# A change to a kernel

A Trainium2 kernel in Tile. Each change is traced through the code before it is run; then its result is given, and at the end why.

## The inputs

From the reference program:

~~~python
D_MODEL = 1024
BATCH = 1
SEQ = 256
DEPTH = 2
N_A_LAYERS = DEPTH // 2
N_B_LAYERS = DEPTH - N_A_LAYERS
CHUNK = 128
A_EXPAND = 2
A_WIDTH = A_EXPAND * D_MODEL
A_GROUPS = 16
A_GROUP_DIM = A_WIDTH // A_GROUPS
HEAD_DIM = 64
N_Q_HEADS = D_MODEL // HEAD_DIM
N_KV_HEADS = max(1, N_Q_HEADS // 8)
Q_PER_KV = N_Q_HEADS // N_KV_HEADS
B_WIDTH = N_Q_HEADS * HEAD_DIM
KV_WIDTH = N_KV_HEADS * HEAD_DIM
WINDOW = 128
ROPE_THETA = 10000.0
EPS = 1e-5
N_MIXERS = 2
N_RET_LAYERS = (DEPTH + 1) // 2
N_MLA_LAYERS = DEPTH // 2
DN_ALPHA = (2.0 * DEPTH) ** 0.25
DN_BETA = (8.0 * DEPTH) ** -0.25
LN_EPS = 1e-5
ROPE_BASE = 10000.0
RET_HEADS = 4
RET_DK = D_MODEL // RET_HEADS
RET_DV = 2 * RET_DK
RET_HK = RET_HEADS * RET_DK
RET_HV = RET_HEADS * RET_DV
RET_IN = 2 * RET_HK + 2 * RET_HV
RET_CHUNK = 128
MLA_HEADS = 8
MLA_NOPE = 128
MLA_ROPE = 64
MLA_VDIM = 128
MLA_Q_RANK = 384
MLA_KV_RANK = 256
MLA_IN = MLA_Q_RANK + MLA_KV_RANK + MLA_ROPE
MLA_QBLOCK = 128
PEER_HEADS = 8
def setup_inputs(seed=0):
    out = dict(first_inputs(seed))
    for name, value in second_inputs(seed + 1).items():
        if name != "x":
            out[name + "_2"] = value
    return out
def setup_inputs(seed=0):
    import zlib
    import numpy as np
    out = dict(_drawn_inputs(seed))
    spreads = {}
    factors = {'a_norm_g': 5.345,
     'a_ln_g': 8.0,
     'a_ln_b': 8.0,
     'a_bs': 8.0,
     'kv_norm_g': 8.0,
     'b_kv': 4.573,
     'b_norm_g': 8.0,
     'b_bq': 8.0,
     'b_sinks': 3.894,
     'ret_gn_g_2': 8.0,
     'ret_gn_b_2': 8.0,
     'mla_q_norm_2': 8.0,
     'mla_kv_norm_2': 8.0,
     'peer_u_2': 2.94}
    for name, (base, spread) in spreads.items():
        noise = np.random.default_rng([zlib.crc32(name.encode()), seed]).standard_normal(out[name].shape)
        drawn = base * np.exp(spread * noise) if base else spread * noise
        out[name] = __import__('jax').numpy.asarray(drawn.astype(out[name].dtype))
    for name, factor in factors.items():
        out[name] = (out[name] * factor).astype(out[name].dtype)
    return out
~~~

## The kernel

This version passes the check below.

~~~python
import math
from contextlib import ExitStack
import numpy as np
import concourse.bass as bass
import concourse.tile as tile
from concourse import mybir
from concourse._compat import with_exitstack
F32 = mybir.dt.float32
F32R = mybir.dt.float32r
F16 = mybir.dt.float16
I32 = mybir.dt.int32
U32 = mybir.dt.uint32
AF = mybir.ActivationFunctionType
ALU = mybir.AluOpType
AX = mybir.AxisListType
D = 1024
KB = 8
EPS = 1e-5
ALPHA = 4.0 ** 0.25
NEG = -3.0e38
NCAND = [16 // (a + 1) for a in range(16)]
NC50 = sum(NCAND)
AHEAD = 300
NSPLIT = 5
U1 = 16
U2 = 64
PASSES = ((0, 64, 64, 7), (64, 64, 62, 7))
NT = 8
GSCALE = 2.0 ** 15
class Net:
    def __init__(s, ctx, tc, aps):
        s.ctx, s.tc, s.nc, s.d = ctx, tc, tc.nc, aps
        nc = s.nc
        s.cp = ctx.enter_context(tc.tile_pool(name="consts", bufs=1))
        s.wps = [ctx.enter_context(tc.tile_pool(name="weights", bufs=2))]
        s.turn = 0
        tc.cur_priority += 2 * AHEAD
        s.sp = ctx.enter_context(tc.tile_pool(name="small", bufs=4))
        s.ps = ctx.enter_context(tc.tile_pool(name="psum", bufs=4, space=bass.MemoryType.PSUM))
        s.xh = s.cp.tile([128, KB, 256], F32R, name="xh")
        s.xl = s.cp.tile([128, KB, 256], F32R, name="xl")
        s.iota = s.cp.tile([128, 128], F32, name="iota")
        nc.gpsimd.iota(s.iota, pattern=[[1, 128]], base=0, channel_multiplier=0,
                       allow_small_or_imprecise_dtypes=True)
        s.ident = s.cp.tile([128, 128], F32, name="ident")
        nc.gpsimd.memset(s.ident, 1.0)
        nc.gpsimd.affine_select(s.ident, s.ident, pattern=[[1, 128]], compare_op=ALU.is_equal, fill=0.0,
                                base=0, channel_multiplier=-1)
        s.eps = s.cp.tile([128, 1], F32, name="eps")
        nc.vector.memset(s.eps, EPS)
        s.al = [s.cp.tile([128, 128], F32R, name=f"al{i}") for i in range(2)]
        with tc.tile_pool(name="pal", bufs=1) as p:
            al = p.tile([128, 128], F32, name="al")
            nc.vector.tensor_scalar(al, s.ident, ALPHA, None, op0=ALU.mult)
            s.split(s.al[0], s.al[1], al)
    def phase(s, es, name):
        s.wps.append(es.enter_context(s.tc.tile_pool(name="w" + name, bufs=2)))
        es.callback(s.wps.pop)
        return es.enter_context(s.tc.tile_pool(name=name, bufs=1))
    def mm(s, tag="mm"):
        p = s.ps.tile([128, 512], F32, name="mm", tag=tag, bufs=4)
        return p
    @staticmethod
    def weave(main, side):
        n = 0
        for j, f in enumerate(main):
            f()
            want = (j + 1) * len(side) // len(main)
            for g in side[n:want]:
                g()
            n = want
    def accs(s):
        return [[s.ps.tile([128, 512], F32, name="acc", tag="acc", bufs=4) for _ in range(2)]
                for _ in range(2)]
    def unit(s, ap, cut=512):
        nc, n = s.nc, ap.shape[-1]
        wp = s.wps[s.turn % len(s.wps)]
        s.turn += 1
        parts = []
        with s.tc.high_priority(AHEAD):
            w = wp.tile([128, 1024], F32, name="w", tag="w", bufs=3)
            nc.sync.dma_start(w[:, :n], ap)
            for c in range(0, n, cut):
                m = min(cut, n - c)
                wh = wp.tile([128, 512], F32R, name="wh", tag="wh", bufs=NSPLIT)
                wl = wp.tile([128, 512], F32R, name="wl", tag="wl", bufs=NSPLIT)
                s.split(wh[:, :m], wl[:, :m], w[:, c:c + m])
                parts.append((wh, wl))
        return [cut, parts]
    @staticmethod
    def cols(w, c0, n):
        cut, parts = w
        hi, lo = parts[c0 // cut]
        c = c0 % cut
        return hi[:, c:c + n], lo[:, c:c + n]
    def split(s, hi, lo, src):
        s.nc.scalar.copy(hi, src)
        s.nc.vector.tensor_tensor(lo, src, hi.bitcast(F32), op=ALU.subtract)
    def mm3(s, out, a, b, start, stop):
        s.nc.tensor.matmul(out, a[0], b[0], start=start, stop=False)
        s.nc.tensor.matmul(out, a[0], b[1], start=False, stop=False)
        s.nc.tensor.matmul(out, a[1], b[0], start=False, stop=stop)
    def bcast(s, pool, ap, n, name, **kw):
        t = pool.tile([128, n], F32, name=name, **kw)
        s.nc.sync.dma_start(t, bass.AP(tensor=ap.tensor, offset=ap.offset, ap=[[0, 128], [1, n]]))
        return t
    def transposes(s, src, n):
        p = s.mm()
        for j in range(n):
            s.nc.tensor.transpose(p[:, j * 128:(j + 1) * 128], src(j), s.ident)
        return p
    def split_t(s, src, xh, xl, nk=KB):
        for tt in range(2):
            s.split_rows(src(tt), tt, xh, xl, nk)
    def split_rows(s, row, tt, xh, xl, nk=KB):
        for k0 in range(0, nk, 4):
            n = min(4, nk - k0)
            p = s.transposes(lambda j: row[:, (k0 + j) * 128:(k0 + j) * 128 + 128], n)
            pv = p[:, :n * 128].rearrange("p (k t) -> p k t", t=128)
            s.split(xh[:, k0:k0 + n, tt * 128:(tt + 1) * 128],
                    xl[:, k0:k0 + n, tt * 128:(tt + 1) * 128], pv)
    def rstd_of(s, ss, scale):
        sd = s.sp.tile([128, 1], F32, name="sd")
        s.nc.scalar.activation(sd, ss, AF.Sqrt, bias=s.eps, scale=scale)
        r = s.sp.tile([128, 1], F32, name="rstd")
        s.nc.vector.reciprocal(r, sd)
        return r
    def rms(s, pool, x):
        trash = pool.tile([128, x.shape[-1]], F32, name="trash", tag="trash", bufs=1)
        ss = s.sp.tile([128, 1], F32, name="ss")
        s.nc.scalar.activation(trash, x, AF.Square, accum_out=ss)
        return s.rstd_of(ss, 1.0 / x.shape[-1])
    def aggregate(s, st):
        mv = s.sp.tile([128, 2], F32, name="bnmv")
        s.nc.vector.bn_aggr(mv, st)
        return mv[:, 0:1], s.rstd_of(mv[:, 1:2], 1.0)
    def moments(s, chunks):
        st = s.sp.tile([128, len(chunks), 6], F32, name="bnst")
        for i, c in enumerate(chunks):
            s.nc.vector.bn_stats(st[:, i, :], c)
        return s.aggregate(st)
    def o1(s, units, n_units, lhs, outs, n=512):
        per = 1024 // n
        nk = n_units * per
        for u in range(n_units):
            s.o1_unit(s.unit(units(u)), u, nk, lhs, outs, n)
    def o1_unit(s, w, u, nk, lhs, outs, n=512):
        per = 1024 // n
        for j in range(per):
            k = u * per + j
            for tt in range(2):
                sl = slice(tt * 128, tt * 128 + 128)
                s.mm3(outs[tt], (lhs[0][:, k, sl], lhs[1][:, k, sl]),
                      s.cols(w, j * n, n), k == 0, k == nk - 1)
    def o2(s, w, j0, nk, rhs, out):
        for k in range(nk):
            s.mm3(out, s.cols(w, (j0 + k) * 128, 128), (rhs[0][:, k, :], rhs[1][:, k, :]), k == 0, k == nk - 1)
    def out_unit(s, acc, w, y, first, last):
        for n in range(2):
            for tt in range(2):
                s.mm3(acc[tt][n], (y[0][:, tt * 128:tt * 128 + 128], y[1][:, tt * 128:tt * 128 + 128]),
                      s.cols(w, n * 512, 512), first, last)
    def rope(s, pool, dst, src, cos, sin, nh, half):
        nc = s.nc
        n = nh * half
        c = cos[:, None, :].to_broadcast([128, nh, half])
        si = sin[:, None, :].to_broadcast([128, nh, half])
        x1, x2 = src[:, :, :half], src[:, :, half:]
        t = [pool.tile([128, 512], F32, name=f"rp{i}", tag=f"rp{i}", bufs=1) for i in range(4)]
        t = [a[:, :n].rearrange("p (h d) -> p h d", d=half) for a in t]
        nc.vector.tensor_tensor(t[0], x1, c, op=ALU.mult)
        nc.vector.tensor_tensor(t[1], x2, si, op=ALU.mult)
        nc.vector.tensor_tensor(t[2], x2, c, op=ALU.mult)
        nc.vector.tensor_tensor(t[3], x1, si, op=ALU.mult)
        nc.vector.tensor_tensor(dst[:, :, :half], t[0], t[1], op=ALU.subtract)
        nc.vector.tensor_tensor(dst[:, :, half:], t[2], t[3], op=ALU.add)
    def skip_path(s, acc):
        for tt in range(2):
            sl = slice(tt * 128, tt * 128 + 128)
            for n in range(2):
                for j in range(4):
                    k = n * 4 + j
                    o = acc[tt][n][:, j * 128:j * 128 + 128]
                    s.nc.tensor.matmul(o, s.xh[:, k, sl], s.al[0], start=j == 0, stop=False)
                    s.nc.tensor.matmul(o, s.xh[:, k, sl], s.al[1], start=False, stop=False)
                    s.nc.tensor.matmul(o, s.xl[:, k, sl], s.al[0], start=False, stop=False)
    def post_ln(s, room, acc, g_ap, b_ap):
        nc = s.nc
        g, b = room[0], room[1]
        for t, ap in ((g, g_ap), (b, b_ap)):
            nc.sync.dma_start(t, bass.AP(tensor=ap.tensor, offset=ap.offset, ap=[[0, 128], [1, D]]))
        for tt in range(2):
            r = room[2 + tt]
            mu, rstd = s.moments(acc[tt])
            for n in range(2):
                c = slice(n * 512, n * 512 + 512)
                nc.vector.scalar_tensor_tensor(r[:, c], acc[tt][n], mu, g[:, c], op0=ALU.subtract, op1=ALU.mult)
                nc.vector.scalar_tensor_tensor(r[:, c], r[:, c], rstd, b[:, c], op0=ALU.mult, op1=ALU.add)
        return room[2:]
    def next_x(s, rows):
        s.split_t(lambda tt: rows[tt], s.xh, s.xl)
    def gmlp(s, h):
        s.h = h
        nc, d = s.nc, s.d
        with ExitStack() as es:
            p = s.phase(es, "pa")
            with s.tc.high_priority():
                for tt in range(2):
                    nc.sync.dma_start(s.h[:, tt, :], d["x"][tt * 128:tt * 128 + 128, :])
                g = s.bcast(p, d["a_norm_g"], D, "ang")
                xn = p.tile([128, 2, D], F32, name="xn")
                for tt in range(2):
                    r = s.rms(p, s.h[:, tt, :])
                    nc.vector.scalar_tensor_tensor(xn[:, tt, :], s.h[:, tt, :], r, g, op0=ALU.mult, op1=ALU.mult)
                s.next_x([xn[:, tt, :] for tt in range(2)])
            X = (s.xh, s.xl)
            v = p.tile([128, 2, 2048], F32, name="v")
            st = p.tile([128, 2, 4, 6], F32, name="vst")
            for c in range(4):
                outs = [s.mm(), s.mm()]
                s.o1(lambda u: d["a_v"][c * 4 + u], 4, X, outs)
                for tt in range(2):
                    nc.scalar.copy(v[:, tt, c * 512:(c + 1) * 512], outs[tt])
                    nc.vector.bn_stats(st[:, tt, c, :], outs[tt])
            lg = s.bcast(p, d["a_ln_g"], 2048, "lg")
            lb = s.bcast(p, d["a_ln_b"], 2048, "lb")
            bs = s.bcast(p, d["a_bs"], 2048, "bs")
            wsT = p.tile([128, 16, 128], F32, name="wsT")
            nc.sync.dma_start(wsT, d["a_wsT"].rearrange("s (g t) -> s g t", t=128))
            nc.gpsimd.affine_select(wsT, wsT, pattern=[[0, 16], [1, 128]], compare_op=ALU.is_ge,
                                    fill=0.0, base=0, channel_multiplier=-1)
            mv = [s.aggregate(st[:, tt]) for tt in range(2)]
            def norm_v(c):
                cc = slice(c * 512, c * 512 + 512)
                for tt in range(2):
                    vt = v[:, tt, cc]
                    nc.vector.scalar_tensor_tensor(vt, vt, mv[tt][0], lg[:, cc], op0=ALU.subtract, op1=ALU.mult)
                    nc.vector.scalar_tensor_tensor(vt, vt, mv[tt][1], lb[:, cc], op0=ALU.mult, op1=ALU.add)
            acc = s.accs()
            def gate(f):
                gp = s.mm()
                s.o2(s.unit(d["a_g"][f]), 0, KB, X, gp[:, :256])
                sg = p.tile([128, 256], F32, name="sg", bufs=2)
                nc.scalar.activation(sg, gp[:, :256], AF.Silu)
                up = s.mm()
                s.o2(s.unit(d["a_u"][f]), 0, KB, X, up[:, :256])
                ug = p.tile([128, 256], F32, name="ug", bufs=3)
                nc.vector.tensor_tensor(ug, up[:, :256], sg, op=ALU.mult)
                return ug
            ys = {}
            def mix(f, ug):
                sv = s.mm()
                for tt in range(2):
                    nc.tensor.matmul(sv[:, tt * 128:tt * 128 + 128], v[:, tt, f * 128:(f + 1) * 128],
                                     wsT[:, f, :], start=True, stop=True)
                y = p.tile([128, 2, 128], F32, name="y", bufs=2)
                nc.vector.tensor_tensor(y, sv[:, :256].rearrange("p (c t) -> p c t", t=128),
                                        bs[:, None, f * 128:(f + 1) * 128].to_broadcast([128, 2, 128]), op=ALU.add)
                y = y.rearrange("p c t -> p (c t)")
                nc.vector.tensor_tensor(y, y, ug, op=ALU.mult)
                yh = p.tile([128, 256], F32R, name="yh", bufs=3)
                yl = p.tile([128, 256], F32R, name="yl", bufs=3)
                s.split(yh, yl, y)
                ys[f] = (yh, yl)
            def out(f):
                s.out_unit(acc, s.unit(d["a_out"][f]), ys.pop(f), f == 0, f == 15)
            norm_v(0)
            ugs = {0: gate(0)}
            for f in range(16):
                if f + 1 < 16:
                    ugs[f + 1] = gate(f + 1)
                if f % 4 == 1 and f < 12:
                    norm_v(f // 4 + 1)
                mix(f, ugs.pop(f))
                if f:
                    out(f - 1)
            out(15)
            s.residual(acc)
    def residual(s, acc, *only):
        for tt in only or range(2):
            for n in range(2):
                hs = s.h[:, tt, n * 512:(n + 1) * 512]
                s.nc.vector.tensor_tensor(hs, hs, acc[tt][n], op=ALU.add)
    def swa(s):
        nc, d = s.nc, s.d
        with ExitStack() as es:
            p = s.phase(es, "pb")
            kg = s.bcast(p, d["kv_norm_g"], D, "kg")
            bg = s.bcast(p, d["b_norm_g"], D, "bg")
            fg = s.bcast(p, d["final_norm_g"], D, "fg")
            bkv = s.bcast(p, d["b_kv"], 256, "bkv")
            bq = s.bcast(p, d["b_bq"], D, "bq")
            sink = s.bcast(p, d["b_sinks"], 16, "sink")
            cs = p.tile([128, 2, 2, 32], F32, name="cs")
            nc.sync.dma_start(cs, d["swa_cs"].rearrange("p (a t f) -> p a t f", a=2, t=2))
            zero = p.tile([128, 512], F32, name="zero")
            nc.gpsimd.memset(zero, 0.0)
            mask = [p.tile([128, 512], F32, name=f"mask{i}") for i in range(2)]
            nc.gpsimd.affine_select(mask[0].rearrange("p (h j) -> p h j", j=128),
                                    zero.rearrange("p (h j) -> p h j", j=128),
                                    pattern=[[0, 4], [-1, 128]], compare_op=ALU.is_ge, fill=NEG, base=0,
                                    channel_multiplier=1)
            m1 = mask[1].rearrange("p (h c j) -> p h c j", h=2, c=2)
            z1 = zero.rearrange("p (h c j) -> p h c j", h=2, c=2)
            nc.gpsimd.affine_select(m1[:, :, 0, :], z1[:, :, 0, :], pattern=[[0, 2], [1, 128]],
                                    compare_op=ALU.is_gt, fill=NEG, base=0, channel_multiplier=-1)
            nc.gpsimd.affine_select(m1[:, :, 1, :], z1[:, :, 1, :], pattern=[[0, 2], [-1, 128]],
                                    compare_op=ALU.is_ge, fill=NEG, base=0, channel_multiplier=1)
            x2 = [p.tile([128, KB, 256], F32R, name=f"x2{i}", tag="xy", bufs=2) for i in range(2)]
            for tt in range(2):
                r = s.rms(p, s.h[:, tt, :])
                for gain, xh, xl in ((kg, x2[0], x2[1]), (bg, s.xh, s.xl)):
                    xk = p.tile([128, D], F32, name="xk", bufs=2)
                    nc.vector.scalar_tensor_tensor(xk, s.h[:, tt, :], r, gain, op0=ALU.mult, op1=ALU.mult)
                    s.split_rows(xk, tt, xh, xl)
            X = (s.xh, s.xl)
            kv = p.tile([128, 2, 256], F32, name="kv")
            kd = p.tile([128, 2, 2, 2, 64], F32, name="kd")
            outs = [s.mm("acc"), s.mm("acc")]
            s.o1(lambda u: d["b_kvw"][u], 2, x2, [o[:, :256] for o in outs], n=256)
            for tt in range(2):
                nc.vector.tensor_tensor(kv[:, tt, :], outs[tt][:, :256], bkv, op=ALU.add)
                s.rope(p, kd[:, tt, :, 0, :], kv[:, tt, :128].rearrange("p (h d) -> p h d", d=64),
                       cs[:, 0, tt, :], cs[:, 1, tt, :], 2, 32)
                nc.scalar.copy(kd[:, tt, :, 1, :], kd[:, tt, :, 0, :])
            kT = p.tile([128, 2, 256], F32, name="kT")
            tp = s.transposes(lambda j: kd[:, j % 2, j // 2].rearrange("p a d -> p (a d)"), 4)
            nc.scalar.copy(kT, tp.rearrange("p (h t) -> p h t", t=256))
            qT = p.tile([128, 8, 256], F32, name="qT")
            sinks = sink.rearrange("p (k j a) -> p k a j", k=2, a=2)
            PT = [p.tile([128, 1 + c, 2, 2, 4, 128], F32, name=f"PT{c}") for c in range(2)]
            def q_units(c):
                outs = [s.mm("acc"), s.mm("acc")]
                return outs, [lambda u=u: s.o1_unit(s.unit(d["b_q"][c * 4 + u]), u, KB, X, outs) for u in range(4)]
            def q_rope(c, outs):
                cc = slice(c * 512, c * 512 + 512)
                for tt in range(2):
                    q = p.tile([128, 512], F32, name="q", bufs=2)
                    nc.vector.tensor_tensor(q, outs[tt], bq[:, cc], op=ALU.add)
                    q3 = q.rearrange("p (h d) -> p h d", d=64)
                    s.rope(p, q3, q3, cs[:, 0, tt, :], cs[:, 1, tt, :], 8, 32)
                    tp = s.transposes(lambda j: q[:, j * 128:j * 128 + 128], 4)
                    nc.scalar.copy(qT[:, c * 4:c * 4 + 4, tt * 128:tt * 128 + 128],
                                   tp.rearrange("p (k t) -> p k t", t=128))
            def attend(ch, kvh, a, j0):
                nh, nk = (4, 1) if ch == 0 else (2, 2)
                sc = s.mm()
                b = a * 64
                for j in range(nh):
                    nc.tensor.matmul(sc[:, j * nk * 128:(j + 1) * nk * 128],
                                     qT[b:b + 64, kvh * 4 + j0 + j, ch * 128:ch * 128 + 128],
                                     kT[b:b + 64, kvh, 0:nk * 128], start=True, stop=True)
                sm = p.tile([128, 512], F32, name="sm", bufs=3)
                nc.vector.scalar_tensor_tensor(sm, sc, 0.125, mask[ch], op0=ALU.mult, op1=ALU.add)
                s3 = sm.rearrange("p (h k) -> p h k", h=nh)
                st = p.tile([128, 6, 4], F32, name="swst", bufs=3)
                mx, nm, den, es_ = (st[:, i, :nh] for i in range(4))
                sk = sinks[:, kvh, a, j0:j0 + nh]
                nc.vector.tensor_reduce(mx, s3, axis=AX.X, op=ALU.max)
                nc.vector.tensor_tensor(mx, mx, sk, op=ALU.max)
                nc.vector.tensor_scalar(nm, mx, -1.0, None, op0=ALU.mult)
                nc.vector.tensor_tensor(es_, sk, mx, op=ALU.subtract)
                nc.scalar.activation(es_, es_, AF.Exp)
                for j in range(nh):
                    nc.scalar.activation(s3[:, j, :], s3[:, j, :], AF.Exp, bias=nm[:, j:j + 1],
                                         accum_out=den[:, j:j + 1])
                nc.vector.tensor_tensor(den, den, es_, op=ALU.add)
                nc.vector.reciprocal(den, den)
                nc.vector.tensor_tensor(s3, s3, den[:, :, None].to_broadcast([128, nh, nk * 128]), op=ALU.mult)
                tp = s.transposes(lambda j: sm[:, j * 128:j * 128 + 128], 4)
                nc.scalar.copy(PT[ch][:, :, kvh, a, j0:j0 + nh, :], tp.rearrange("p (j c q) -> p c j q", c=nk, q=128))
            heads = lambda kvh: [lambda ch=ch, a=a, j0=j0: attend(ch, kvh, a, j0)
                                 for ch in range(2) for a in range(2) for j0 in range(0, 4, 4 - 2 * ch)]
            yh, yl = (p.tile([128, 8, 256], F32R, name=f"y{i}", tag="xy", bufs=2) for i in range(2))
            sg = p.tile([128, 8, 256], F32, name="sg")
            def g_unit(f):
                gp = s.mm("acc")
                s.o2(s.unit(d["b_g"][f]), 0, KB, X, gp[:, :256])
                nc.scalar.activation(sg[:, f, :], gp[:, :256], AF.Silu)
            def values(kvh, ch):
                o = s.mm()
                for a in range(2):
                    for c in range(1 + ch):
                        nc.tensor.matmul(o[a * 64:a * 64 + 64, :], kv[:, c, 128 + kvh * 64:192 + kvh * 64],
                                         PT[ch][:, c, kvh, a].rearrange("p j q -> p (j q)"),
                                         start=c == 0, stop=c == ch)
                bl, sl = slice(kvh * 4, kvh * 4 + 4), slice(ch * 128, ch * 128 + 128)
                y = sg[:, bl, sl]
                nc.vector.tensor_tensor(y, y, o.rearrange("p (j q) -> p j q", q=128), op=ALU.mult)
                s.split(yh[:, bl, sl], yl[:, bl, sl], y)
            o0, u0 = q_units(0)
            s.weave(u0, [])
            o1, u1 = q_units(1)
            q_rope(0, o0)
            s.weave(u1, heads(0)[:2])
            q_rope(1, o1)
            s.weave([lambda f=f: g_unit(f) for f in range(8)], heads(0)[2:] + heads(1))
            for kvh in range(2):
                for ch in range(2):
                    values(kvh, ch)
            acc = s.accs()
            for f in range(8):
                s.out_unit(acc, s.unit(d["b_out"][f]), (yh[:, f, :], yl[:, f, :]), f == 0, f == 7)
            for tt in range(2):
                s.residual(acc, tt)
                r = s.rms(p, s.h[:, tt, :])
                nc.vector.scalar_tensor_tensor(s.h[:, tt, :], s.h[:, tt, :], r, fg, op0=ALU.mult, op1=ALU.mult)
                s.split_rows(s.h[:, tt, :], tt, s.xh, s.xl)
    def tables(s, tp):
        nc, d = s.nc, s.d
        s.cos = tp.tile([128, 2, 128], F32, name="cos")
        s.sin = tp.tile([128, 2, 128], F32, name="sin")
        s.cs32 = s.cp.tile([128, 2, 2, 32], F32, name="cs32")
        with s.tc.tile_pool(name="ptab", bufs=1) as p:
            inv = s.bcast(p, d["inv_freq"], 128, "inv")
            pi = p.tile([128, 2], I32, name="pi")
            nc.sync.dma_start(pi, d["pos"])
            pf = p.tile([128, 2], F32, name="pf")
            nc.vector.tensor_copy(pf, pi)
            ang = p.tile([128, 2, 128], F32, name="ang")
            for tt in range(2):
                nc.vector.tensor_scalar(ang[:, tt, :], inv, pf[:, tt:tt + 1], None, op0=ALU.mult)
            n = p.tile([128, 2, 128], F32, name="n")
            ni = p.tile([128, 2, 128], I32, name="ni")
            nc.vector.tensor_scalar(n, ang, 1.0 / (2 * math.pi), None, op0=ALU.mult)
            nc.vector.tensor_copy(ni, n)
            nc.vector.tensor_copy(n, ni)
            c1 = 6.28125
            c2 = float(np.float32(np.round((2 * math.pi - c1) * 2 ** 21) / 2 ** 21))
            c3 = 2 * math.pi - c1 - c2
            f2 = lambda t: t.rearrange("p a f -> p (a f)")
            for c in (c1, c2, c3):
                nc.vector.scalar_tensor_tensor(f2(ang), f2(n), -c, f2(ang), op0=ALU.mult, op1=ALU.add)
            for op, c in ((ALU.is_gt, -2 * math.pi), (ALU.is_lt, 2 * math.pi)):
                lim = math.pi if op == ALU.is_gt else -math.pi
                nc.vector.tensor_scalar(n, ang, lim, c, op0=op, op1=ALU.mult)
                nc.vector.tensor_tensor(ang, ang, n, op=ALU.add)
            lim = 3.1415925
            nc.vector.tensor_scalar(ang, ang, lim, -lim, op0=ALU.min, op1=ALU.max)
            nc.scalar.activation(s.sin, ang, AF.Sin)
            nc.vector.tensor_scalar(n, ang, -1.0, None, op0=ALU.mult)
            nc.vector.tensor_tensor(n, n, ang, op=ALU.max)
            nc.vector.tensor_scalar(n, n, -1.0, math.pi / 2, op0=ALU.mult, op1=ALU.add)
            nc.scalar.activation(s.cos, n, AF.Sin)
            nc.vector.tensor_copy(s.cs32[:, 0], s.cos[:, :, 0:128:4])
            nc.vector.tensor_copy(s.cs32[:, 1], s.sin[:, :, 0:128:4])
    def retention(s):
        nc, d = s.nc, s.d
        with ExitStack() as es:
            p = s.phase(es, "pc")
            s.tables(p)
            l = s.bcast(p, d["decay"], 8, "l")
            y, w, m, q0 = (p.tile([128, 8], F32, name=f"lg{i}") for i in range(4))
            nc.scalar.activation(y, l, AF.Exp)
            nc.vector.tensor_scalar(w, y, -1.0, 1.0, op0=ALU.mult, op1=ALU.add)
            nc.scalar.activation(q0, w, AF.Ln)
            nc.vector.tensor_scalar(w, w, -1.0, None, op0=ALU.add)
            nc.vector.tensor_scalar(m, w, 0.0, None, op0=ALU.is_equal)
            nc.vector.tensor_tensor(w, w, m, op=ALU.add)
            nc.vector.reciprocal(w, w)
            nc.vector.tensor_tensor(q0, q0, w, op=ALU.mult)
            nc.vector.tensor_tensor(q0, q0, m, op=ALU.subtract)
            lgam = p.tile([128, 8], F32, name="lgam")
            nc.vector.scalar_tensor_tensor(lgam, q0, -1.0, y, op0=ALU.mult, op1=ALU.mult)
            nc.vector.tensor_scalar(m, m, -2.0, None, op0=ALU.mult)
            nc.vector.tensor_tensor(m, m, y, op=ALU.mult)
            nc.vector.tensor_tensor(lgam, lgam, m, op=ALU.add)
            dl = p.tile([128, 2, 256], F32, name="dl")
            nc.gpsimd.iota(dl, pattern=[[-128, 2], [1, 256]], base=0, channel_multiplier=-1,
                           allow_small_or_imprecise_dtypes=True)
            dp = p.tile([128, 512], F32, name="dp")
            dn = p.tile([128, 512], F32, name="dn")
            d2 = dl.rearrange("p a n -> p (a n)")
            nc.vector.tensor_scalar(dp, d2, 0.0, None, op0=ALU.max)
            nc.vector.tensor_scalar(dn, d2, -1.0, 0.0, op0=ALU.mult, op1=ALU.max)
            dec = p.tile([128, 4, 512], F32, name="dec")
            for h in range(4):
                nc.vector.tensor_scalar(d2, dn, lgam[:, 4 + h:5 + h], None, op0=ALU.mult)
                nc.vector.scalar_tensor_tensor(d2, dp, lgam[:, h:h + 1], d2, op0=ALU.mult, op1=ALU.add)
                nc.scalar.activation(dec[:, h, :], d2, AF.Exp)
            X = (s.xh, s.xl)
            qk = [p.tile([128, 8, 256], F32, name=f"qk{i}") for i in range(2)]
            for c in range(4):
                outs = [s.mm(), s.mm()]
                s.o1(lambda u: d["r_qk"][c * 4 + u], 4, X, outs)
                for tt in range(2):
                    ro = p.tile([128, 512], F32, name="ro", bufs=2)
                    r3 = ro.rearrange("p (h d) -> p h d", d=256)
                    s.rope(p, r3, outs[tt].rearrange("p (h d) -> p h d", d=256), s.cos[:, tt, :], s.sin[:, tt, :],
                           2, 128)
                    tp = s.transposes(lambda j: ro[:, j * 128:j * 128 + 128], 4)
                    nc.scalar.activation(qk[c // 2][:, (c % 2) * 4:(c % 2) * 4 + 4, tt * 128:tt * 128 + 128],
                                         tp.rearrange("p (k t) -> p k t", t=128), AF.Copy,
                                         scale=1.0 if c < 2 else 1.0 / 16)
            S = p.tile([128, 4, 2, 256], F32, name="S")
            for h in range(4):
                sc = s.mm()
                for mt in range(2):
                    for k in range(2):
                        nc.tensor.matmul(sc[:, mt * 256:mt * 256 + 256], qk[1][:, h * 2 + k, mt * 128:mt * 128 + 128],
                                         qk[0][:, h * 2 + k, :], start=k == 0, stop=k == 1)
                nc.vector.tensor_tensor(S[:, h].rearrange("p m n -> p (m n)"), sc, dec[:, h, :], op=ALU.mult)
            v = p.tile([128, 2, 4, 512], F32, name="v")
            yn = p.tile([128, 2, 4, 512], F32, name="yn")
            for h in range(4):
                outs = [s.mm(), s.mm()]
                s.o1(lambda u: d["r_v"][h * 4 + u], 4, X, outs)
                for tt in range(2):
                    nc.scalar.copy(v[:, tt, h, :], outs[tt])
                for nt in range(2):
                    yp = s.mm()
                    for mt in range(2):
                        nc.tensor.matmul(yp, S[:, h, mt, nt * 128:nt * 128 + 128], v[:, mt, h, :],
                                         start=mt == 0, stop=mt == 1)
                    mu, rstd = s.moments([yp])
                    nc.vector.tensor_scalar(yn[:, nt, h, :], yp, mu, rstd, op0=ALU.subtract, op1=ALU.mult)
            gng = p.tile([128, 16], F32, name="gng")
            gnb = p.tile([128, 16], F32, name="gnb")
            nc.sync.dma_start(gng, d["gn_g"])
            nc.sync.dma_start(gnb, d["gn_b"])
            acc = s.accs()
            s.skip_path(acc)
            ys = {}
            def gate(f):
                gp = s.mm()
                s.o2(s.unit(d["r_g"][f]), 0, KB, X, gp[:, :256])
                sg = p.tile([128, 256], F32, name="sg", bufs=2)
                nc.scalar.activation(sg, gp[:, :256], AF.Silu)
                tp = s.transposes(lambda j: yn[:, j, f // 4, (f % 4) * 128:(f % 4) * 128 + 128], 2)
                y = p.tile([128, 256], F32, name="y", bufs=2)
                nc.scalar.activation(y, tp[:, :256], AF.Identity, scale=gng[:, f:f + 1], bias=gnb[:, f:f + 1])
                nc.vector.tensor_tensor(y, y, sg, op=ALU.mult)
                yh = p.tile([128, 256], F32R, name="yh", bufs=4)
                yl = p.tile([128, 256], F32R, name="yl", bufs=4)
                s.split(yh, yl, y)
                ys[f] = (yh, yl)
            for f in range(18):
                if f < 16:
                    gate(f)
                if f > 1:
                    s.out_unit(acc, s.unit(d["r_out"][f - 2]), ys.pop(f - 2), False, f == 17)
            room = p.tile([128, 4, D], F32, name="room")
            s.next_x(s.post_ln([room[:, j, :] for j in range(4)], acc, d["ln_mix_g"][0], d["ln_mix_b"][0]))
    def mla(s):
        nc, d = s.nc, s.d
        with ExitStack() as es:
            p = s.phase(es, "pe")
            qg = s.bcast(p, d["mla_q_norm"], 384, "qg")
            kg = s.bcast(p, d["mla_kv_norm"], 256, "kg")
            cos, sin = s.cs32[:, 0], s.cs32[:, 1]
            acc = s.accs()
            for k in range(KB):
                w = s.unit(d["m_in"][k], 384)
                for tt in range(2):
                    sl = slice(tt * 128, tt * 128 + 128)
                    for n, (c0, c1) in enumerate(((0, 384), (384, 704))):
                        s.mm3(acc[tt][n][:, :c1 - c0], (s.xh[:, k, sl], s.xl[:, k, sl]),
                              s.cols(w, c0, c1 - c0), k == 0, k == KB - 1)
            cq = p.tile([128, 2, 384], F32, name="cq")
            ck = p.tile([128, 2, 256], F32, name="ck")
            kr = p.tile([128, 2, 2, 64], F32, name="kr")
            for tt in range(2):
                r = s.rms(p, acc[tt][0][:, :384])
                nc.vector.scalar_tensor_tensor(cq[:, tt, :], acc[tt][0][:, :384], r, qg, op0=ALU.mult, op1=ALU.mult)
                r = s.rms(p, acc[tt][1][:, :256])
                nc.vector.scalar_tensor_tensor(ck[:, tt, :], acc[tt][1][:, :256], r, kg, op0=ALU.mult, op1=ALU.mult)
                s.rope(p, kr[:, tt, 0:1, :], acc[tt][1][:, None, 256:320], cos[:, tt, :], sin[:, tt, :], 1, 32)
                nc.scalar.copy(kr[:, tt, 1, :], kr[:, tt, 0, :])
            cqT = [p.tile([128, 3, 256], F32R, name=f"cqT{i}") for i in range(2)]
            ckT = [p.tile([128, 2, 256], F32R, name=f"ckT{i}") for i in range(2)]
            s.split_t(lambda tt: cq[:, tt], cqT[0], cqT[1], 3)
            s.split_t(lambda tt: ck[:, tt], ckT[0], ckT[1], 2)
            krT = p.tile([128, 256], F32, name="krT")
            tp = s.transposes(lambda j: kr[:, j].rearrange("p a d -> p (a d)"), 2)
            nc.scalar.copy(krT, tp[:, :256])
            qnT = p.tile([128, 8, 256], F32, name="qnT")
            knT = p.tile([128, 8, 256], F32, name="knT")
            qrT = p.tile([128, 4, 256], F32, name="qrT")
            v = p.tile([128, 2, D], F32, name="v")
            outs = [s.mm(), s.mm()]
            k = 0
            for u in range(2):
                n = 2 if u == 0 else 1
                w = s.unit(d["m_uqr"][:, u * 1024:u * 1024 + n * 512])
                for j in range(n):
                    for tt in range(2):
                        sl = slice(tt * 128, tt * 128 + 128)
                        s.mm3(outs[tt], (cqT[0][:, k, sl], cqT[1][:, k, sl]),
                              s.cols(w, j * 512, 512), k == 0, k == 2)
                    k += 1
            for tt in range(2):
                ro = p.tile([128, 512], F32, name="ro", bufs=2)
                s.rope(p, ro.rearrange("p (h d) -> p h d", d=64), outs[tt].rearrange("p (h d) -> p h d", d=64),
                       cos[:, tt, :], sin[:, tt, :], 8, 32)
                tp = s.transposes(lambda j: ro[:, j * 128:j * 128 + 128], 4)
                nc.scalar.copy(qrT[:, :, tt * 128:tt * 128 + 128], tp.rearrange("p (k t) -> p k t", t=128))
            for u in range(4):
                w = s.unit(d["m_uqn"][u], 384)
                o = s.mm()
                for j in range(2):
                    s.o2(w, j * 3, 3, cqT, o[:, j * 256:j * 256 + 256])
                nc.scalar.copy(qnT[:, u * 2:u * 2 + 2, :], o.rearrange("p (h t) -> p h t", t=256))
            for u in range(2):
                w = s.unit(d["m_ukn"][u])
                for j0 in range(0, 4, 2):
                    o = s.mm()
                    for j in range(2):
                        s.o2(w, (j0 + j) * 2, 2, ckT, o[:, j * 256:j * 256 + 256])
                    nc.scalar.copy(knT[:, u * 4 + j0:u * 4 + j0 + 2, :], o.rearrange("p (h t) -> p h t", t=256))
            vp = s.accs()
            for k in range(2):
                w = s.unit(d["m_uv"][k])
                s.out_unit(vp, w, (ckT[0][:, k, :], ckT[1][:, k, :]), k == 0, k == 1)
            for tt in range(2):
                for n in range(2):
                    nc.scalar.copy(v[:, tt, n * 512:(n + 1) * 512], vp[tt][n])
            scale = 192.0 ** -0.5
            oh = p.tile([128, 8, 256], F32R, name="oh")
            ol = p.tile([128, 8, 256], F32R, name="ol")
            for h0 in range(0, 8, 2):
                PT = p.tile([128, 2, 2, 2, 128], F32, name="PT", bufs=2)
                for j in range(2):
                    hh = h0 + j
                    sc = s.mm()
                    for qt in range(2):
                        sl = slice(qt * 128, qt * 128 + 128)
                        o = sc[:, qt * 256:qt * 256 + 256]
                        nc.tensor.matmul(o, qnT[:, hh, sl], knT[:, hh, :], start=True, stop=False)
                        nc.tensor.matmul(o, qrT[j * 64:j * 64 + 64, hh // 2, sl], krT[j * 64:j * 64 + 64, :],
                                         start=False, stop=True)
                    st = p.tile([128, 2, 2], F32, name="mst", bufs=3)
                    nm, den = st[:, 0, :], st[:, 1, :]
                    nc.vector.tensor_reduce(nm, sc.rearrange("p (h k) -> p h k", h=2), axis=AX.X, op=ALU.max)
                    nc.vector.tensor_scalar(nm, nm, -scale, None, op0=ALU.mult)
                    P = p.tile([128, 2, 256], F32, name="P", bufs=3)
                    for qt in range(2):
                        nc.scalar.activation(P[:, qt, :], sc[:, qt * 256:qt * 256 + 256], AF.Exp, bias=nm[:, qt:qt + 1],
                                             scale=scale, accum_out=den[:, qt:qt + 1])
                    nc.vector.reciprocal(den, den)
                    nc.vector.tensor_tensor(P, P, den[:, :, None].to_broadcast([128, 2, 256]), op=ALU.mult)
                    tp = s.transposes(lambda i: P[:, i // 2, (i % 2) * 128:(i % 2) * 128 + 128], 4)
                    nc.scalar.copy(PT[:, j], tp.rearrange("p (a c q) -> p c a q", a=2, c=2))
                o = s.mm()
                for j in range(2):
                    hh = h0 + j
                    for c in range(2):
                        nc.tensor.matmul(o[:, j * 256:j * 256 + 256], v[:, c, hh * 128:hh * 128 + 128],
                                         PT[:, j, c].rearrange("p a q -> p (a q)"), start=c == 0, stop=c == 1)
                s.split(oh[:, h0:h0 + 2, :], ol[:, h0:h0 + 2, :], o.rearrange("p (h t) -> p h t", t=256))
            acc = s.accs()
            s.skip_path(acc)
            for f in range(8):
                s.out_unit(acc, s.unit(d["m_out"][f]), (oh[:, f, :], ol[:, f, :]), False, f == 7)
            room = p.tile([128, 4, D], F32, name="room")
            s.next_x(s.post_ln([room[:, j, :] for j in range(4)], acc, d["ln_mix_g"][1], d["ln_mix_b"][1]))
    def route(s, p, tt, s16, i16, tabs, scratch):
        nc = s.nc
        flat = scratch.rearrange("p b t -> p (b t)")
        take = lambda o, *shape: flat[:, o:o + math.prod(shape)].rearrange(
            *{2: ("p (a b) -> p a b",), 3: ("p (a b c) -> p a b c",)}[len(shape)],
            **dict(zip("abc", shape)))
        S4 = s16.rearrange("p (h c) k -> p h c k", c=2)
        I4 = i16.rearrange("p (h c) k -> p h c k", c=2)
        cse = take(0, 2, 8, NC50)
        cs, ce = cse[:, 0], cse[:, 1]
        rm = take(1024, 5, 128)
        e1, ts, pf, e = (rm[:, j, :].rearrange("p (h k) -> p h k", k=16) for j in range(4))
        e = rm[:, 3, :]
        pu = rm[:, 4, :].bitcast(U32).rearrange("p (h k) -> p h k", k=16)
        nc.vector.tensor_scalar(e1, I4[:, :, 0, :], 128.0, None, op0=ALU.mult)
        for dst, a1, a2 in ((cs, S4[:, :, 0, :], S4[:, :, 1, :]), (ce, e1, I4[:, :, 1, :])):
            o = 0
            for a in range(8):
                n = NCAND[a]
                nc.vector.tensor_tensor(dst[:, :, o:o + n], a1[:, :, a:a + 1].to_broadcast([128, 8, n]),
                                        a2[:, :, 0:n], op=ALU.add)
                o += n
            nc.vector.tensor_tensor(dst[:, :, o:], a1[:, :, 8:16], a2[:, :, 0:1].to_broadcast([128, 8, 8]),
                                    op=ALU.add)
        yield
        for h in range(8):
            s.top16(flat[:, 1728:1792], ts[:, h, :], pu[:, h, :], cs[:, h, :])
            yield
        nc.vector.tensor_copy(pf, pu)
        oh = take(1792, 16, NC50)
        for h in range(8):
            nc.vector.tensor_tensor(oh, s.iota[:, None, :NC50].to_broadcast([128, 16, NC50]),
                                    pf[:, h, :, None].to_broadcast([128, 16, NC50]), op=ALU.is_equal)
            nc.vector.tensor_tensor(oh, oh, ce[:, h, None, :].to_broadcast([128, 16, NC50]), op=ALU.mult)
            nc.vector.tensor_reduce(e[:, h * 16:h * 16 + 16], oh, axis=AX.X, op=ALU.add)
            yield
        gei = take(2688, 5, 128)
        ei, g = gei[:, 3:, :].bitcast(I32), gei[:, :3, :]
        nc.vector.tensor_copy(ei[:, 0, :], e)
        nc.vector.tensor_scalar(ei[:, 1, :], ei[:, 0, :], 127, None, op0=ALU.bitwise_and)
        nc.vector.tensor_scalar(ei[:, 0, :], ei[:, 0, :], 7, None, op0=ALU.logical_shift_right)
        nc.vector.tensor_copy(g[:, 0:2, :], ei)
        g3 = g[:, 2, :].rearrange("p (h k) -> p h k", k=16)
        nc.vector.tensor_tensor(g3, ts, ts[:, :, 0:1].to_broadcast([128, 8, 16]), op=ALU.subtract)
        nc.scalar.activation(g3, g3, AF.Exp)
        den = p.tile([128, 8], F32, name="den")
        nc.vector.tensor_reduce(den, g3, axis=AX.X, op=ALU.add)
        nc.vector.reciprocal(den, den)
        nc.vector.tensor_tensor(g3, g3, den[:, :, None].to_broadcast([128, 8, 16]), op=ALU.mult)
        tp = s.transposes(lambda j: g[:, j, :], 3)
        sl = slice(tt * 128, tt * 128 + 128)
        nc.vector.tensor_copy(tabs[0][:, sl], tp[:, :128])
        nc.vector.tensor_copy(tabs[1][:, sl], tp[:, 128:256])
        rest = rm[:, 4, :]
        nc.vector.tensor_scalar(rest, tp[:, 256:384], GSCALE, None, op0=ALU.mult)
        for j in range(2):
            part = tabs[2][:, j, sl]
            nc.vector.tensor_copy(part, rest)
            if j == 0:
                nc.vector.tensor_tensor(rest, rest, part, op=ALU.subtract)
    def top16(s, rest, vals, idx, src):
        nc = s.nc
        rest = rest[:, :src.shape[-1]]
        nc.vector.max(vals[:, 0:8], src)
        nc.vector.max_index(idx[:, 0:8], vals[:, 0:8], src)
        nc.vector.match_replace(rest, vals[:, 0:8], src, NEG)
        nc.vector.max(vals[:, 8:16], rest)
        nc.vector.max_index(idx[:, 8:16], vals[:, 8:16], rest)
    def peer(s, i):
        nc, d = s.nc, s.d
        with ExitStack() as es:
            pw = es.enter_context(s.tc.tile_pool(name=f"pw{i}", bufs=1))
            X = (s.xh, s.xl)
            hst = pw.tile([128, 128, 256], F32, name="hst")
            tabs = [pw.tile([128, 256], F32, name=f"tab{j}") for j in range(2)]
            tabs.append(pw.tile([128, 2, 256], F16, name="tabg"))
            p = pw
            si = hst[:, 116:120, :].rearrange("p (t a) (x k) -> p t a x k", a=2, k=16)
            rest = hst[:, 115, :]
            s16 = [si[:, t, 0] for t in range(2)]
            i16 = [si[:, t, 1].bitcast(U32) for t in range(2)]
            skv = hst[:, 120:, :].rearrange("p b t -> p (b t)")
            nc.sync.dma_start(skv, d[f"p_sk{i}"])
            def u_block(b):
                hp = s.mm("acc")
                s.o2(s.unit(d[f"p_u{i}"][b]), 0, KB, X, hp[:, :256])
                nc.scalar.activation(hst[:, b, :], hp[:, :256], AF.Gelu)
            def q_unit(c):
                sk = skv[:, c * 128:c * 128 + 128]
                qp = s.mm()
                s.o2(s.unit(d[f"p_q{i}"][c]), 0, KB, X, qp[:, :256])
                qT = p.tile([128, 256], F32, name="qT", tag="wd", bufs=4)
                nc.scalar.copy(qT, qp[:, :256])
                sc = s.mm()
                for tt in range(2):
                    o = sc[:, tt * 128:tt * 128 + 128]
                    nc.tensor.matmul(o, qT[:, tt * 128:tt * 128 + 128], sk, start=True, stop=True)
                ss = p.tile([128, 256], F32, name="ss", tag="wd", bufs=4)
                nc.scalar.copy(ss, sc[:, :256])
                for tt in range(2):
                    s.top16(rest[:, tt * 128:tt * 128 + 128], s16[tt][:, c, :], i16[tt][:, c, :],
                            ss[:, tt * 128:tt * 128 + 128])
            def v_block(b):
                wh = p.tile([128, 256], F32R, name="wdh", tag="wd", bufs=4)
                wl = p.tile([128, 256], F32R, name="wdl", tag="wd", bufs=4)
                s.split(wh, wl, hst[:, b, :])
                s.out_unit(acc, s.unit(d[f"p_v{i}"][b]), (wh, wl), False, b == 127)
            def gate(t0, b0, nb, act):
                gp = s.gates(p, t0, b0, nb, tabs, t0 // NT * act % 8 < act)
                hv = hst[:, b0:b0 + nb, t0:t0 + NT].rearrange("p b t -> p t b")
                nc.vector.scalar_tensor_tensor(hv, gp[:, :NT * nb].rearrange("p (t b) -> p t b", b=nb), 1.0 / GSCALE, hv,
                                               op0=ALU.mult, op1=ALU.mult)
            s.weave([lambda c=c: q_unit(c) for c in range(16)], [lambda b=b: u_block(b) for b in range(U1)])
            steps = []
            for tt in range(2):
                i16f = si[:, tt, 1]
                nc.vector.tensor_copy(i16f, i16[tt])
                g = s.route(p, tt, s16[tt], i16f, tabs, hst[:, 86 + 14 * tt:100 + 14 * tt, :])
                steps += [lambda g=g: next(g, None)] * 18
            s.weave([lambda b=b: u_block(b) for b in range(U1, U2)], steps)
            blocks = [lambda b=b: u_block(b) for b in range(U2, 128)]
            for b0, nb, n, act in PASSES:
                s.weave(blocks[:n], [lambda t=t: gate(t, b0, nb, act) for t in range(0, 256, NT)])
                blocks = blocks[n:]
                if b0 == 0:
                    for f in blocks:
                        f()
                    acc = s.accs()
                    s.skip_path(acc)
                    blocks = [lambda b=b: v_block(b) for b in range(128)]
            for f in blocks:
                f()
            room = [hst[:, 4 * j:4 * j + 4, :].rearrange("p b t -> p (b t)") for j in range(4)]
            rows = s.post_ln(room, acc, d["ln_ffn_g"][i], d["ln_ffn_b"][i])
            if i == 0:
                s.next_x(rows)
            else:
                for tt in range(2):
                    nc.sync.dma_start(s.out[tt * 128:tt * 128 + 128, :], rows[tt])
    def gates(s, p, t0, b0, nb, tabs, act):
        nc = s.nc
        i1t, i2t, gt = tabs
        sl = slice(t0, t0 + NT)
        a = p.tile([128, NT, 128], F16, name="ga", tag="ga", bufs=2)
        if act:
            for j0 in range(0, NT, 4):
                q = p.tile([128, 4, 128], F32, name="gq", tag="gq", bufs=1)
                for j in range(4):
                    t = t0 + j0 + j
                    nc.scalar.activation(q[:, j, :], s.iota, AF.Square, scale=-1.0, bias=i2t[:, t:t + 1])
                nc.scalar.activation(a[:, j0:j0 + 4, :], q, AF.Relu, scale=-1.0, bias=1.0)
        else:
            nc.vector.tensor_tensor(a, s.iota[:, None, :].to_broadcast([128, NT, 128]),
                                    i2t[:, sl, None].to_broadcast([128, NT, 128]), op=ALU.is_equal)
        e = p.tile([128, NT, nb], F16, name="ge1", tag="g3", bufs=2)
        nc.vector.tensor_tensor(e, s.iota[:, None, b0:b0 + nb].to_broadcast([128, NT, nb]),
                                i1t[:, sl, None].to_broadcast([128, NT, nb]), op=ALU.is_equal)
        b = p.tile([128, 2, NT, nb], F16, name="gb", tag="g2", bufs=2)
        nc.vector.tensor_tensor(b, e[:, None].to_broadcast([128, 2, NT, nb]),
                                gt[:, :, sl, None].to_broadcast([128, 2, NT, nb]), op=ALU.mult)
        gp = s.mm()
        for j in range(NT):
            for k in range(2):
                nc.tensor.matmul(gp[:, j * nb:(j + 1) * nb], a[:, j, :], b[:, k, j, :], start=k == 0, stop=k == 1)
        return gp
@with_exitstack
def tile_net(ctx: ExitStack, tc: tile.TileContext, aps, out):
    s = Net(ctx, tc, aps)
    s.out = out[0]
    with tc.tile_pool(name="first", bufs=1) as p:
        h = p.tile([128, 2, D], F32, name="h")
        s.gmlp(h)
        s.swa()
    s.retention()
    s.peer(0)
    s.mla()
    s.peer(1)
def _o1(w):
    k, n = w.shape
    return w.reshape(k // 256, 2, 128, n // 512, 512).transpose(3, 0, 2, 1, 4).reshape(-1, 128, 1024)
def _o2(w):
    k, n = w.shape
    return w.reshape(k // 128, 128, n // 128, 128).transpose(2, 1, 0, 3).reshape(n // 128, 128, k)
def _rows(w):
    return w.reshape(-1, 128, w.shape[-1])
def _layouts(a):
    L = {}
    L["x"] = a["x"][0]
    wi = a["a_w_in"][0]
    L["a_norm_g"] = a["a_norm_g"][0]
    L["a_u"], L["a_v"], L["a_g"] = _o2(wi[:, :2048]), _o1(wi[:, 2048:4096]), _o2(wi[:, 4096:])
    L["a_ln_g"], L["a_ln_b"] = a["a_ln_g"][0], a["a_ln_b"][0]
    L["a_wsT"] = a["a_ws"][0].transpose(2, 0, 1).reshape(128, 2048)
    L["a_bs"] = a["a_bs"][0].reshape(2048)
    L["a_out"] = _rows(a["a_w_out"][0])
    L["kv_norm_g"], L["b_kv"] = a["kv_norm_g"], a["b_kv"]
    L["b_kvw"] = a["w_kv"].reshape(2, 4, 128, 256).transpose(0, 2, 1, 3).reshape(2, 128, 1024)
    L["b_norm_g"] = a["b_norm_g"][0]
    L["b_q"], L["b_g"] = _o1(a["b_w_in"][0][:, :1024]), _o2(a["b_w_in"][0][:, 1024:])
    L["b_bq"], L["b_sinks"] = a["b_bq"][0], a["b_sinks"][0]
    L["b_out"] = _rows(a["b_w_out"][0])
    L["final_norm_g"] = a["final_norm_g"]
    L["pos"] = a["positions_2"].reshape(2, 128).T
    rw = a["ret_w_in_2"][0]
    L["r_qk"], L["r_v"], L["r_g"] = _o1(rw[:, :2048]), _o1(rw[:, 2048:4096]), _o2(rw[:, 4096:])
    L["decay"] = a["ret_log1m_decay_2"][0].reshape(8)
    L["gn_g"] = a["ret_gn_g_2"][0].reshape(16, 128).T
    L["gn_b"] = a["ret_gn_b_2"][0].reshape(16, 128).T
    L["r_out"] = _rows(a["ret_w_out_2"][0])
    L["m_in"] = _rows(a["mla_w_in_2"][0])
    L["mla_q_norm"], L["mla_kv_norm"] = a["mla_q_norm_2"][0], a["mla_kv_norm_2"][0]
    uq = a["mla_w_uq_2"][0].reshape(3, 128, 8, 192)
    L["m_uqn"] = uq[..., :128].reshape(3, 128, 4, 2, 128).transpose(2, 1, 3, 0, 4).reshape(4, 128, 768)
    L["m_uqr"] = uq[..., 128:].transpose(1, 0, 2, 3).reshape(128, 1536)
    uk = a["mla_w_ukv_2"][0].reshape(2, 128, 8, 256)
    L["m_ukn"] = uk[..., :128].reshape(2, 128, 2, 4, 128).transpose(2, 1, 3, 0, 4).reshape(2, 128, 1024)
    L["m_uv"] = uk[..., 128:].reshape(2, 128, 1024)
    L["m_out"] = _rows(a["mla_w_out_2"][0])
    for i in range(2):
        L[f"p_q{i}"] = _o2(a["peer_w_q_2"][i])
        L[f"p_sk{i}"] = a["peer_sub_keys_2"][i].reshape(16, 128, 128).transpose(2, 0, 1).reshape(128, 2048)
        L[f"p_u{i}"] = a["peer_u_2"][i].reshape(128, 128, 8, 128).transpose(0, 3, 2, 1).reshape(128, 128, 1024)
        L[f"p_v{i}"] = _rows(a["peer_v_2"][i])
    for n in ("ln_mix_g", "ln_mix_b", "ln_ffn_g", "ln_ffn_b"):
        L[n] = a[n + "_2"]
    return {k: np.ascontiguousarray(v) for k, v in L.items()}
def _constants():
    inv = lambda dh: np.float32(10000.0) ** (-np.arange(0, dh, 2, dtype=np.float32) / np.float32(dh))
    ang = np.arange(256, dtype=np.float32)[:, None] * inv(64)[None, :]
    cs = np.stack([np.cos(ang), np.sin(ang)]).astype(np.float32)
    return {"inv_freq": inv(256).astype(np.float32),
            "swa_cs": np.ascontiguousarray(cs.reshape(2, 2, 128, 32).transpose(2, 0, 1, 3).reshape(128, 128))}
def kernel(**inputs):
    import concourse.bacc as bacc
    from concourse.bass_utils import run_bass_kernel_spmd
    nc = bacc.Bacc("TRN2", target_bir_lowering=False, num_devices=1)
    arrays = {}
    for name, a in {**_layouts({k: np.asarray(v) for k, v in inputs.items()}), **_constants()}.items():
        arrays[f"in_{name}"] = a
    aps = {k[3:]: nc.dram_tensor(k, a.shape, mybir.dt.from_np(a.dtype), kind="ExternalInput").ap()
           for k, a in arrays.items()}
    out = nc.dram_tensor("out_0", (1, 256, 1024), F32, kind="ExternalOutput").ap()
    with tile.TileContext(nc) as tc:
        tile_net(tc, aps, out)
    r = run_bass_kernel_spmd(nc, [arrays], core_ids=[0])
    return r.results[0]["out_0"]
~~~

## The check

Each version is built for the chip and then run in the instruction-level simulator with its race detector on. The run must end, and the outputs must be finite and agree with the reference within bounds. A version can fail by a data race, a semaphore race, a deadlock, NaN or inf, wrong values, a read of memory that it has not written, or a refusal by the build. The simulator fills memory that was never written with NaN and refuses most reads of bytes that still belong to an earlier tile. Tile gives a tile its slot at its first write; tiles of one tag take their slots in the order in which the code first writes them, while other ready work may be reordered; a deadlock over slots is found when the kernel is built.

## Change 1, to the kernel above

~~~diff
--- before.py
+++ after.py
@@ -23,8 +23,8 @@
 AHEAD = 300
 NSPLIT = 5
 U1 = 16
-U2 = 64
-PASSES = ((0, 64, 64, 7), (64, 64, 62, 7))
+U2 = 60
+PASSES = ((0, 60, 68, 6), (60, 64, 60, 6),(124,4,64,0))
 NT = 8
 GSCALE = 2.0 ** 15
 class Net:
~~~

### Trace

1. The hunk, line by line.
 - `U2 = 60` (was 64) moves the split between the u_blocks woven with routing and those woven with the first gate pass, which touches rows of `hst` and the "acc" PSUM tag.
 - `PASSES` becomes three entries. These set `b0`, `nb`, `n` and `act`, which touch the tags "g3", "g2", "ga", "gq" and "mm", and the slices of `s.iota`, `hst` and `gp`.

2. u_block coverage. The first weave runs b = 0..15 beside the 16 q_units. The second runs `range(U1, U2)`, 16..59, which is 44 blocks. `blocks` starts as 60..127, which is 68 entries, and pass one has n = 68, so `blocks[:68]` takes all and `blocks[n:]` is empty. The `b0 == 0` branch then runs no leftovers. Every row is written once.

3. Do all routing steps still run within 44 blocks? `steps` holds 2 × 18 = 36 entries. `want` is (j+1)·36//44: 0 at j = 0, 18 at j = 21, 36 at j = 43. `route` yields 1 + 8 + 8 = 17 times, so the 18th `next(g, None)` runs the tail that writes `tabs`. Both generators finish before pass one.

4. Do u_blocks overwrite routing data early? Scratch is rows 86..99 and 100..113, `rest` row 115, `si` rows 116..119 and `skv` rows 120..127. The routing weave reaches only row 59. Rows 86 and above are written in pass one, after all route code has been traced, and Tile orders these overlaps through its access history of `hst`. Closed by `range(U1, U2)`.

5. Gate coverage: 0..59, 60..123 and 124..127 are disjoint and total 128. Each pass makes 32 gates, t0 = 0, 8, .., 248. The last `want` values are 68·32//68, 60·32//60 and 64·32//64, all 32, so no gate is dropped.

6. Does any v_block read an ungated row?
 - After pass one, `acc` and the 128 v_blocks are made.
 - Pass two runs v_block 0..59 beside gates on 60..123, and pass one has gated 0..59.
 - Pass three takes the next 64, v_block 60..123, beside gates on 124..127. Rows 60..123 were gated in pass two.
 - The final `for f in blocks` runs 124..127 after pass three's gates.
 The slice `blocks[n:]` closes it, and `stop` still falls on `b == 127`.

7. Does pass one gate rows not yet produced? Gates there read rows 0..59, whose Gelu writes were all traced by the second weave; the concurrent u_blocks start at row 60. No missing write follows.

8. Shapes in `gates`. For nb = 60, 64, 4, `gp[:, j*nb:(j+1)*nb]` ends at 480, 512 and 32 columns, all in one 2 KiB bank. The middle trip j = 4, nb = 60 writes columns 240..299. `s.iota[:, None, 124:128]` is in range. The view `gp[:, :NT * nb]` with b = nb has 8 × nb elements and matches `hv`, and only written columns are read.

9. Accumulation in the bank: each j does k = 0 with start, then k = 1. By the Trainium skill's PSUM page, a start clears bits, not data, over the bank on the quadrants it writes, so an open group elsewhere in the bank on those quadrants would lose its sum. Groups here are sequential and each pair closes before the next j, so no open group is hit. A tile has its own bank, and "acc" is not shared with it.

10. Tags whose size changes: "g3" sees 8·60, then 8·64, then 8·4 fp16; "g2" twice that. Slots of one tag are sized to the maximum, so the growth from 60 to 64 fits, and the maximum equals that for nb = 64. SBUF does not grow.

11. Operand legality: nb = 60 gives 120-byte row steps and nb = 4 gives 8-byte ones, multiples of the 2-byte element. PSUM offsets are multiples of 4 bytes, read by VectorE with one PSUM input and `hv` in SBUF.

12. `act` values. `t0 // NT * act % 8 < act` with 6 gives 0, 6, 4, 2, so three gates in four use ScalarE. With 0, `0 < 0` is false and every pass-three gate uses `is_equal`. For integer indices Square then Relu(1 − x) gives the same 0/1 values. "gq" merely goes unused in pass three.

13. Slot deadlock: can pass three wait on itself? Gates take "mm", "ga", "g3", "g2"; v_blocks take "wd" and weight slots, and `acc` is held by v_blocks alone. Gate tiles are released by the gate's own matmuls and VectorE ops, none of which needs a later v_block. No cycle appears.

14. Weighing: no fault was found. The riskiest new access is v_block 60..123 beside the third pass, closed by `blocks = blocks[n:]` leaving 124..127 for after the gates. Values should stay the same; the forecast is a pass.

Verdict before the run: it passes the check (chance of passing: 95 in 100).

### Result

The version passed the check.

## Why change 1 passed

A near version read memory that it had not written, or went out of bounds:

~~~text
RuntimeError: Attempt to read data for sbuf tensor hst_5859 (id: 1151) accessed memory that's potentially conflicting with
  - qk1_3649 (line 482, id: 680)
~~~

From that version to this one:

~~~diff
--- before.py
+++ after.py
@@ -25,5 +25,5 @@
 U1 = 16
 U2 = 60
-PASSES = ((0, 64, 68, 6), (64, 64, 63, 6))
+PASSES = ((0, 60, 68, 6), (60, 64, 60, 6),(124,4,64,0))
 NT = 8
 GSCALE = 2.0 ** 15
~~~

The tightest spot is the start of pass one. `gate` views `hst[:, b0:b0 + nb, t0:t0 + NT]`, so every gate needs all `nb` rows already written by `u_block`. The second weave ends at row 59 (`range(U1, U2)`, `U2 = 60`), and the pass's own side-by-side blocks start at row 60.

In the near version pass one was `(0, 64, 68, 6)`. With 68 blocks and 32 gates, `want = (j + 1) * len(side) // len(main)` is 0, 0, then 96 // 68 = 1. The first gate therefore follows u_blocks 60, 61 and 62 and reads rows 0..63 while row 63 is unwritten. Those bytes still belonged to retention's `qk[1]`, hence the message's `hst` against `qk1`. The message does not print the row; row 63 follows from the count.

`(0, 60, 68, 6)` makes the gated rows 0..59, all written before. Rows 60..123 and 124..127 are gated by later passes, after `blocks[:68]` has produced every row, and `blocks = blocks[n:]` holds v_blocks back until their rows are gated. The deciding rule, from the code and message: `b0 + nb` of pass one must not exceed `U2` plus the number of u_blocks that the pass runs before its first gate, three here; keeping it at or below `U2` is enough.

On a chip. No chip run of this version is shown, and a pass in the simulator leaves that open.

The trace in hindsight. The forecast was right, and step 7 decided it: gates read rows 0..59 while the concurrent u_blocks start at row 60.

Step 7 has one false phrase, "all traced by the second weave": that weave writes 16..59, and rows 0..15 come from the first, beside the q_units. The conclusion stands. Step 13's "`acc` is held by v_blocks alone" is also false: `skip_path` writes it before them and `post_ln` reads it after, which makes no cycle.

The other counts recompute: 44 blocks, 36 steps, 17 yields, 32 gates per pass, 480, 512 and 32 columns. Step 14 calls v_block 60..123 riskiest; the near version broke at step 7's place instead. The pass settles the slot doubt of step 13 for the build.

To carry over. When a change moves the row at which production is interleaved with a consumer, compare the consumer's full row range on its first trip with the rows already produced, using the weave's own counts. Then check that each later stage takes only rows the consumer has finished.
